# A change to a kernel

A Trainium2 kernel in raw Bass. Each change is traced through the code before it is run; then its result is given, and at the end why.

## The inputs

From the reference program:

~~~python
D_MODEL = 1024
BATCH = 1
SEQ = 512
DEPTH = 2
N_MIXERS = 2
N_NSA_LAYERS = (DEPTH + N_MIXERS - 1) // N_MIXERS
N_SSD_LAYERS = DEPTH // N_MIXERS
NSA_HEADS = 16
NSA_HEAD_DIM = 64
NSA_KV_GROUPS = 4
NSA_HEADS_PER_GROUP = NSA_HEADS // NSA_KV_GROUPS
COMP_BLOCK = 32
COMP_STRIDE = 16
COMP_HIDDEN = 256
SEL_BLOCK = 64
N_SELECT = 16
N_LOCAL_BLOCKS = 2
WINDOW = 512
N_BRANCHES = 3
WIN_Q_BLOCK = 128
SEL_Q_BLOCK = 16
NSA_Q_DIM = NSA_HEADS * NSA_HEAD_DIM
NSA_KV_DIM = NSA_KV_GROUPS * NSA_HEAD_DIM
NSA_PROJ_DIM = NSA_Q_DIM + 2 * N_BRANCHES * NSA_KV_DIM + NSA_HEADS * N_BRANCHES
SSD_EXPAND = 2
SSD_D_INNER = SSD_EXPAND * D_MODEL
SSD_HEAD_DIM = 64
SSD_HEADS = SSD_D_INNER // SSD_HEAD_DIM
SSD_GROUPS = 4
SSD_STATE = 128
SSD_CONV = 4
SSD_CHUNK = 128
SSD_CONV_DIM = SSD_D_INNER + 2 * SSD_GROUPS * SSD_STATE
SSD_PROJ_DIM = SSD_D_INNER + SSD_CONV_DIM + SSD_HEADS
FFN_HIDDEN = 2816
FFN_CONV = 3
RMS_EPS = 1e-6
NEG_INF = -1e30
SEL_FORCE = 1e9
DEPTH_2 = 1
CHUNK = 64
def setup_inputs(seed=0):
    out = dict(first_inputs(seed))
    for name, value in second_inputs(seed + 1).items():
        if name != "x":
            out[name + "_2"] = value
    return out
def setup_inputs(seed=0):
    import zlib
    import numpy as np
    out = dict(_drawn_inputs(seed))
    spreads = {}
    factors = {'ssd_conv_b': 3.601, 'ssd_d': 3.685, 'ada_b_2': 3.679, 'norm_gains_2': 8.0}
    for name, (base, spread) in spreads.items():
        noise = np.random.default_rng([zlib.crc32(name.encode()), seed]).standard_normal(out[name].shape)
        drawn = base * np.exp(spread * noise) if base else spread * noise
        out[name] = __import__('jax').numpy.asarray(drawn.astype(out[name].dtype))
    for name, factor in factors.items():
        out[name] = (out[name] * factor).astype(out[name].dtype)
    return out
~~~

## The kernel

This version passes the check below. Parts that the changes do not touch are left out, as marked.

~~~python
from contextlib import ExitStack
import numpy as np
import concourse.bass as bass
from concourse import mybir
F32 = mybir.dt.float32
F32R = mybir.dt.float32r
ALU = mybir.AluOpType
ACT = mybir.ActivationFunctionType
AX = mybir.AxisListType
P = 128
S = 512
NT = S // P
# ... lines 13 to 17 left out
HD = 64
NQ = 8
NC = (S - 32) // 16 + 1
SH = 32
CH = 24
DT_AT = CH
NZ = 16
# ... lines 25 to 31 left out
IN_RING = (0, 1, 6, 7, 2, 3)
# ... lines 33 to 37 left out
SLOTS = 4
# ... lines 39 to 47 left out
START, TILES, PARTS, FIRST = {}, {}, {}, {}
# ... lines 49 to 57 left out
    START[_name], TILES[_name], PARTS[_name], FIRST[_name] = len(PANELS), _n, _parts, _lead
# ... lines 59 to 88 left out
EV, MV = {}, {}
_n = 0
for _name, _k in [("NSA_IN", 17), ("UP1", 44), ("SSD_IN", 41), ("UP2", 44), ("CONV_IN", 24), ("UP3", 44)]:
    EV[_name] = _n
    _n += _k
MV = {_name: 8 * _n for _n, _name in enumerate(SEAMS)}
# ... lines 95 to 101 left out
HEAD, TAIL = 0, 1
# ... lines 103 to 161 left out
Q_PANEL = (11, 12, 13, 14, 17, 18, 19, 20)
K_PANEL = {9: (0, 0), 10: (1, 0), 15: (0, 1), 16: (1, 1)}
class Chain:
    def __init__(self, eng, sem):
        self.eng, self.sem, self.n, self.off = eng, sem, 0, 0
# ... lines 167 to 170 left out
    def wait(self, value=None):
        self.eng.wait_ge(self.sem, self.n + self.off if value is None else value)
def build(nc, w8, w22, xT, params, heads, w_cmp, w_ada, out):
    with ExitStack() as ctx:
        def sem(name):
            return ctx.enter_context(nc.semaphore(name))
        base = [16512]
        def sb(name, shape, dt=F32, at=None):
            size = 4 * int(np.prod(shape[1:]))
            size = (size + 31) // 32 * 32
            if at is None:
                at = base[0]
                base[0] += size
            assert at + size <= 229344, (name, at + size)
            t = nc.alloc_sbuf_tensor_at(name, shape, dt, offset=at)
            where[name] = at
            return t
        where = {}
# ... lines 189 to 193 left out
        ssum = sb("ssum", [P, S])
        sqr = sb("sqr", [P, 2, S])
        tmp = sb("tmp", [P, 2, S])
        ident = sb("ident", [P, P])
        ones = sb("ones", [P, P])
# ... lines 199 to 206 left out
        def at(kb):
            return arena + int(kb * 1024)
# ... lines 209 to 243 left out
        ptc = sb("ptc", [P, 2, 2, P], F32, where["ssum"])
        gt = sb("gt", [48, S], F32, where["tmp"])
        hg = sb("hg", [P, 2, 4, 32], F32, where["tmp"] + 2048)
# ... lines 247 to 249 left out
        cv = sb("cv", [P, CH, S], F32, at(32))
        zb = sb("zb", [P, NZ, S], F32, at(80))
        yhi = sb("yhi", [P, NZ, S], F32R, at(48))
        ylo = sb("ylo", [P, NZ, S], F32R, at(16))
# ... lines 254 to 267 stand in the diff
        dtk = sb("dtk", [P, NT, 2, SH], F32, at(126.25))
        acs = sb("acs", [P, 3, NT, SH], F32, at(122.25))
        gst = sb("gst", [P, 3, 4 * NT], F32, at(124))
        dw = sb("dw", [SH, 5, S], F32, at(102))
        cc = sb("cc", [P, KD, S], F32, at(32))
        cy = sb("cy", [P, KD, S], F32, at(48))
        yc_hi = sb("yc_hi", [P, KD, S], F32R, at(64))
        yc_lo = sb("yc_lo", [P, KD, S], F32R, at(80))
# ... lines 276 to 281 stand in the diff
        s_x = [sem(f"x_tile_landed{k}") for k in range(KD)]
        s_first = sem("first_half_panel_landed")
# ... lines 284 to 290 left out
        s_pe = sem("panels_multiplied")
        s_ev = sem("in_tiles_taken")
# ... lines 293 to 350 left out
        s_cv = sem("conv_silu_made")
# ... lines 352 to 354 left out
        s_dtk = sem("dt_kept")
        s_xtp = sem("x_turned")
        s_xd = sem("x_dt_made")
        s_bt = sem("b_kept")
        s_ac = sem("cumsums_made")
        s_acv = sem("cumsums_kept")
        s_dec = sem("decays_made")
# ... lines 362 to 372 stand in the diff
        s_gq = sem("group_squares_made")
        s_gs = sem("group_sums_made")
# ... lines 375 to 377 left out
        s_yk = sem("y_kept")
        s_st = sem("state_products")
        s_stk = sem("state_kept")
        s_out = sem("out_stored")
        def col(name, k=0, rows=P):
            c = COL[name] + k
# ... lines 384 to 390 stand in the diff
            t, qt = step_of(s)
            return x[:, t, qt * P:(qt + 1) * P]
# ... lines 393 to 413 left out
        def in_ring_left(before, name):
            last = {IN_RING[c % 6]: c for c in range(TILES[before])}
            return [[(s_ev, EV[before] + last[out_bank(name, t)] + 1)] for t in range(8)]
        def out_banks_left(name):
            last = {out_bank(name, t): t for t in range(8)}
# ... lines 419 to 424 left out
        def _(sp):
            sp.dma_start(par[:, 0:64], params[:, 0:64]).then_inc(s_gain, 16)
            def load(g):
                src, at_, off, nb = PANELS[g]
                if g >= RAWS:
                    sp.wait_ge(s_raw[g % RAWS], 16 * (g // RAWS))
                    sp.wait_ge(s_lo, g - RAWS + 1)
                panel_of = w8[at_] if src == "w8" else w22[at_][:, off * P:(off + nb) * P]
                sp.dma_start(raw[g % RAWS][:, 0:nb * P], panel_of).then_inc(s_raw[g % RAWS], 16)
            def load_ada(n):
                if n >= ADA_RING:
                    sp.wait_ge(s_ada_w[n % ADA_RING], 16 * (n // ADA_RING))
                    sp.wait_ge(s_ada_k, n - ADA_RING + 1)
                sp.dma_start(ada_w[:, n % ADA_RING, :], w_ada[n // KD, n % KD])\
# ... lines 439 to 444 stand in the diff
            for j in (3, 5, 7):
                load_tokens(j)
            for g, j in ((1, 3), (2, 5)):
                sp.wait_ge(s_x[j], 16)
                load(g)
            sp.wait_ge(s_x[KD - 1], 16)
# ... lines 451 to 458 stand in the diff
                        sp.wait_ge(s_pe, START[name])
                        for n in (2 * k, 2 * k + 1):
                            load_ada(KD * ADA_HALF * half + n)
            at_ = RES["DOWN3"]
            for j in range(KD):
                sp.wait_ge(s_h, at_ + j + 1)
                sp.dma_start(out[:, j, cols_of(HEAD)], h[:, j, cols_of(HEAD)]).then_inc(s_out, 16)
            for j in range(KD):
                if j % 2:
                    sp.wait_ge(s_hd, j // 2 + 1)
                else:
                    sp.wait_ge(s_h, at_ + KD + j // 2 + 1)
                sp.dma_start(out[:, j, cols_of(TAIL)], h[:, j, cols_of(TAIL)]).then_inc(s_out, 16)
            sp.wait_ge(s_out, 16 * 16)
        @block.gpsimd
        def _(pool):
            chain = Chain(pool, s_pool)
            chain(pool.memset(small[:, 30:31], 0.0))
            chain(pool.memset(ident[:, :], 0.0))
            chain(pool.memset(ones[:, :], 1.0))
            chain(pool.memset(mbig[:, :], 0.0))
            chain(pool.memset(mcmp[:, :, :], 0.0))
# ... lines 481 to 492 stand in the diff
                                     base=S - P, pattern=[[-1, S]], channel_multiplier=1))
            chain(pool.affine_select(out=mcmp[:, :, :], in_=mcmp[:, :, :], compare_op=ALU.is_ge, fill=NEG,
                                     base=-31, pattern=[[P, NT], [-16, NC]], channel_multiplier=1))
            chain(pool.affine_select(out=rowok[:, :], in_=rowok[:, :], compare_op=ALU.is_ge, fill=0.0,
                                     base=-31, pattern=[[0, 1]], channel_multiplier=1))
            chain.wait()
            pool.memset(eps, EPS).then_inc(s_const, 1)
            def add_update(name, half, js=range(KD)):
                for j in js:
                    pool.wait_ge(s_add, RES[name] + KD * half + j + 1)
                    hs = cols_of(half)
                    pool.tensor_tensor(h[:, j, hs], tmp[:, j % 2, hs], h[:, j, hs], ALU.add).then_inc(s_h, 1)
            pool.wait_ge(s_sq, 1)
            pool.memset(vz[:, :, :, :], 0.0).then_inc(s_vz, 1)
# ... lines 507 to 532 stand in the diff
            add_update("DOWN3", HEAD)
            add_update("DOWN3", TAIL, range(0, KD, 2))
        @block.tensor
        def _(pe):
            def token_sums(to, src, half, first, last):
                for t in tiles_of(half):
                    mm = pe.matmul(to[:, t:t + 1], src[:, t * P:(t + 1) * P], ones[:, 0:1],
                                   start=first and t == tiles_of(half)[0], stop=last, skip_group_check=True)
                return mm
            def sums_before(q):
# ... lines 543 to 545 left out
                token_sums(stat_ps, ssum, None, True, True).then_inc(s_stat, 1)
            def sums_after(q, half):
# ... lines 548 to 551 left out
                token_sums(stat_ps, sqr[:, 0, :], half, False, True).then_inc(s_stat, 1)
# ... lines 553 to 585 left out
            def project_in(name, q, freed, between=(), in_head=(), third=None):
                def tile_free(t):
                    pe.wait_ge(s_lo, panel(name, t) + 1)
                    if t >= 6:
                        pe.wait_ge(s_ev, EV[name] + t - 6 + 1)
                    else:
                        for sem_, value in freed[t]:
                            pe.wait_ge(sem_, value)
                def lead(half, tiles, hooks=()):
                    for kb in range(KD):
                        pe.wait_ge(s_xt, XT[name] + KD * half + kb + 1)
                        for t in tiles:
                            if kb == 0 and half == HEAD:
                                tile_free(t)
                            mm = product(in_bank(t), panel(name, t), kb, kb, kb == KD - 1, xhi, xlo, cols_of(half))
                            if half == TAIL and kb == KD - 1:
                                mm.then_inc(s_pe, 1)
                        for (tile, block_), extra in hooks:
                            if (tile, block_) == (tiles[-1], kb):
                                extra()
                first = 4 if third else 3
                lead(HEAD, (0, 1, 2), in_head)
                if third:
                    lead(HEAD, (3,), third)
                lead(TAIL, (0, 1, 2))
                if third:
                    lead(TAIL, (3,))
                for t in range(first, TILES[name]):
                    for (tile, _), extra in between:
                        if tile == t:
                            extra()
                    tile_free(t)
                    for kb in range(KD):
                        if q is not None and t == first and kb == KD - 1:
                            sums_before(q)
                        if q is not None and t == first + 1 and kb == KD // 2:
                            spread(q, None)
                        mm = product(in_bank(t), panel(name, t), kb, kb, kb == KD - 1, xhi, xlo)
                    mm.then_inc(s_pe, 1)
# ... lines 625 to 863 left out
            def tail_norm(q, name):
                return [((2, 1), step(sums_after, q, TAIL)), ((2, 3), step(spread_after, q, TAIL, name))]
            project_in("UP1", Q_F1_PRE, out_banks_left("NSA_OUT"), in_head=tail_norm(Q_NSA_POST, "NSA_OUT"))
            project_out("DOWN1", hid_hi, hid_lo, Q_F1_POST, in_ring_left("UP1", "DOWN1"), ada=0)
            def turn_dt():
                pe.wait_ge(s_dt, 8)
                for t in range(NT):
                    for r in range(2):
# ... lines 872 to 902 stand in the diff
                c, g = G // 4, G % 4
                tok = slice(c * P, (c + 1) * P)
                if G:
# ... lines 906 to 926 stand in the diff
                for v in range(2):
                    U = 2 * G + v
                    pe.wait_ge(s_w, U + 1)
                    if c:
                        pe.wait_ge(s_cx, U - 8 + 1)
# ... lines 932 to 947 stand in the diff
                          xdec[:, 8 * g:8 * g + 8, :].rearrange("p h d -> p (h d)"),
                          start=True, stop=True).then_inc(s_st, 1)
            def group_sums(G):
                c, g = G // 4, G % 4
                pe.wait_ge(s_gq, G + 1)
                for r in range(4):
                    mm = pe.matmul(stat_ps[:, 4 * g + c:4 * g + c + 1], tmp[:, 1, r * P:(r + 1) * P], ones[:, 0:1],
                                   start=r == 0, stop=r == 3)
                mm.then_inc(s_gs, 1)
            def spread_group(g):
                for t in range(NT):
                    mm = pe.matmul(bank[(0, 1, 4, 6)[g]][:, t * P:(t + 1) * P],
# ... lines 960 to 984 stand in the diff
                    turn_x(G + 2)
                    products_cb(G + 2)
                if c < NT - 1:
# ... lines 988 to 995 stand in the diff
            pe.wait_ge(s_yk, 4 * NT)
# ... lines 997 to 1001 left out
            project_out("SSD_OUT", yhi, ylo, Q_SSD_POST, [[]] * 4, between=[(4, last_sums), (8, last_spread)])
            project_in("UP2", Q_F2_PRE, out_banks_left("SSD_OUT"), in_head=tail_norm(Q_SSD_POST, "SSD_OUT"))
            def shifted_seam(q, post, out_name, in_name, hi, lo, freed, ada=None):
# ... lines 1005 to 1012 left out
                project_in(in_name, None, out_banks_left(out_name),
                           in_head=[((2, 0), step(spread_after, post, TAIL, out_name))]
# ... lines 1015 to 1024 left out
        def _(act):
# ... lines 1026 to 1237 left out
            st = START["SSD_IN"]
            def ssd_tap(c):
                act.wait_ge(s_ev, EV["SSD_IN"] + c + 1)
                if c > 1:
                    act.wait_ge(s_cv, c - 1)
                act.activation(cacc[:, c % 2, :], spad[:, 3:3 + S], ACT.Identity,
                               scale=col("ssd_w", 4 * c + 3), bias=col("ssd_b", c)).then_inc(s_tap, 1)
            def ssd_silu(c):
                if c > DT_AT:
                    act.wait_ge(s_ev, EV["SSD_IN"] + c + 1)
                    dst = zb[:, c - DT_AT - 1, :]
                else:
                    act.wait_ge(s_cacc, c + 1)
                    dst = cv[:, c, :]
                act.activation(dst, cacc[:, c % 2, :], ACT.Silu).then_inc(s_cv, 1)
            def softplus(part):
                if part == 0:
# ... lines 1255 to 1257 left out
                    act.activation(dw[:, 1, :], dw[:, 1, :], ACT.Exp, scale=-1.0).then_inc(s_dta, 1)
                    act.activation(hpar[:, 2:3], hpar[:, 1:2], ACT.Exp).then_inc(s_dta, 1)
# ... lines 1260 to 1265 stand in the diff
            stats_keep(Q_SSD_PRE)
            ssd_tap(0)
            for c in range(1, 41):
                if c > 2:
                    weight_hi(st + c + SLOTS)
                if c < DT_AT:
                    ssd_tap(c)
                    ssd_silu(c - 1)
                elif c == DT_AT:
                    ssd_silu(c - 1)
# ... lines 1276 to 1313 stand in the diff
                act.wait_ge(s_yk, G + 1)
                if G:
# ... lines 1316 to 1333 stand in the diff
                    group_square(G - 1)
            act.activation(small[:, 13:14], small[:, 12:13], ACT.Sqrt)
            group_square(4 * NT - 1)
            def group_roots(cols, sums):
                act.wait_ge(s_gs, sums)
                act.activation(gst[:, 1, cols], stat_ps[:, cols], ACT.Sqrt, scale=1.0 / (4 * P), bias=eps)\
                    .then_inc(s_gr, 1)
            group_roots(slice(0, 12), 4 * NT - 1)
            for j in range(NZ):
# ... lines 1343 to 1345 left out
                act.activation(yhi[:, j, :], zb[:, j, :], ACT.Copy).then_inc(s_xh, 1)
# ... lines 1347 to 1350 left out
            def shifted_seam(before, name, m, post, q, shift):
# ... lines 1352 to 1358 left out
                def operand(half, j):
                    act.wait_ge(s_hid, MADE[name] + KD * half + j + 1)
                    act.activation(xhi[:, j, cols_of(half)], tmp[:, j % 2, cols_of(half)], ACT.Identity,
                                   bias=mod[:, shift * KD + j:shift * KD + j + 1]).then_inc(s_xh, 1)
# ... lines 1363 to 1408 left out
        def _(dve):
            chain = Chain(dve, s_dve)
            def weight_lo(g):
                if g >= TOTAL:
                    return
                n = PANELS[g][3] * P
                dve.wait_ge(s_hi, g + 1)
                dve.tensor_tensor(wlo[g % SLOTS][:, 0:n], raw[g % RAWS][:, 0:n],
                                  whi[g % SLOTS][:, 0:n].bitcast(F32), ALU.subtract).then_inc(s_lo, 1)
# ... lines 1418 to 1775 left out
            def ssd_convolve(c):
                dve.wait_ge(s_tap, 44 + c + 1)
                for tap in (2, 1, 0):
                    ins = dve.scalar_tensor_tensor(
# ... lines 1780 to 1787 left out
            def softplus(part):
# ... lines 1789 to 1793 left out
                elif part == 1:
                    dve.wait_ge(s_dta, 3)
                    dve.tensor_scalar(dw[:, 2, :], dw[:, 1, :], 1.0, None, ALU.add).then_inc(s_dt, 1)
                    dve.wait_ge(s_dt, 2)
                    chain(dve.tensor_scalar(dw[:, 4, :], dw[:, 2, :], 1.0, 1e-30, ALU.subtract, ALU.max))
                elif part == 2:
                    chain.wait()
                    chain(dve.reciprocal(dw[:, 4, :], dw[:, 4, :]))
                    chain.wait()
                    dve.tensor_tensor(dw[:, 4, :], dw[:, 4, :], dw[:, 1, :], ALU.mult).then_inc(s_dt, 1)
                else:
# ... lines 1805 to 1808 left out
                    chain.wait()
                    dve.tensor_tensor(dw[:, 2, :], dw[:, 2, :], dw[:, 1, :], ALU.mult).then_inc(s_dt, 1)
                    dve.wait_ge(s_dt, 4)
                    dve.tensor_tensor(dw[:, 3, :], dw[:, 3, :], dw[:, 2, :], ALU.add).then_inc(s_dt, 1)
                    dve.wait_ge(s_dt, 5)
                    dve.scalar_tensor_tensor(out=dtt[:, 0, :], in0=dw[:, 0, :], scalar=0.0, in1=dw[:, 3, :],
                                             op0=ALU.max, op1=ALU.add).then_inc(s_dt, 1)
# ... lines 1816 to 1821 stand in the diff
            dve.wait_ge(s_rb, KEPT[Q_SSD_PRE])
            for c in range(41):
                if c == DT_AT + 9:
                    dve.wait_ge(s_dtp, 1)
                    dve.tensor_copy(dtk[:, :, :, :].rearrange("p t r h -> p (t r h)"), bank[5][:, 0:NT * 2 * SH])\
# ... lines 1827 to 1832 stand in the diff
                    chain.wait()
                    dve.tensor_tensor(acs[:, 1, :, :], acs[:, 2, :, :], acs[:, 0, :, :], ALU.subtract)\
                        .then_inc(s_acv, 1)
                if c == DT_AT:
                    dve.wait_ge(s_pe, st + c + 1)
                    dve.tensor_tensor(dw[:, 0, :], in_bank(c)[0:SH, :], rstd_b[0:SH, :], ALU.mult)\
# ... lines 1839 to 1913 stand in the diff
                    .then_inc(s_xt, 1)
            def inverse_roots(cols, roots):
                dve.wait_ge(s_gr, roots)
                dve.reciprocal(gst[:, 2, cols], gst[:, 1, cols]).then_inc(s_gn, 1)
            inverse_roots(slice(0, 12), 1)
            for j in range(NZ):
                g = j // 4
                if j == 8:
                    inverse_roots(slice(12, 16), 2)
# ... lines 1923 to 1936 left out
            def shifted_seam(before, m, post, post_gain, name, q, f):
# ... lines 1938 to 1940 left out
                def modulate(half, j):
                    tok = cols_of(half)
# ... lines 1943 to 2126 left out
        args.append(nc.dram_tensor(name, arrays[name].shape, F32, kind="ExternalInput").ap())
# ... lines 2128 to 2131 left out
~~~

## The check

Each version is built for the chip and then run in the instruction-level simulator with its race detector on. The run must end, and the outputs must be finite and agree with the reference within bounds. A version can fail by a data race, a semaphore race, a deadlock, NaN or inf, wrong values, a read of memory that it has not written, or a refusal by the build. The simulator fills memory that was never written with NaN and refuses most reads of bytes that still belong to an earlier tile.

## Change 1, to the kernel above

~~~diff
--- before.py
+++ after.py
@@ -254,14 +254,16 @@
         xdt = sb("xdt", [P, SH, HD], F32, at(0))
         xdec = sb("xdec", [P, SH, HD], F32, at(8))
         state = sb("state", [P, SH, HD], F32, at(16))
-        btoks = [sb("btok0", [P, 4, P], F32, at(24)), sb("btok1", [P, 4, P], F32, where["tmp"])]
+        btoks = [sb("btok0", [P, 4, P], F32, where["tmp"]), sb("btok1", [P, 4, P], F32, at(24))]
         ebuf = sb("ebuf", [P, 2, S], F32, at(26))
         usum = sb("usum", [P, P], F32, at(129.25))
-        after = sb("after", [P, P], F32, at(129.75))
-        vbuf = [sb("vbuf0", [P, S], F32, where["ssum"]), sb("vbuf1", [P, S], F32, at(127.25)),
-                sb("vbuf2", [P, S], F32, at(124.25)), sb("vbuf3", [P, S], F32, at(120))]
-        cbuf = sb("cbuf", [P, 2, P], F32, at(31))
-        xbuf = sb("xbuf", [P, 4, S], F32, at(112))
+        cbuf = [sb("cbuf0", [P, P], F32, at(129.75)), sb("cbuf1", [P, P], F32, at(31))]
+        rowb = [sb("row0", [P, S], F32, at(112)), sb("row1", [P, S], F32, at(114)),
+                sb("row2", [P, S], F32, at(116)), sb("row3", [P, S], F32, where["ssum"])]
+        xbuf = [sb("xbuf0", [P, S], F32, at(118.25)), sb("xbuf1", [P, S], F32, at(120.25)),
+                sb("xbuf2", [P, S], F32, at(124.25)), sb("xbuf3", [P, S], F32, at(127.25))]
+        cum_t = sb("cum_t", [SH, NT, P], F32, at(127.25))
+        exp_t = sb("exp_t", [SH, NT, P], F32, at(124.25))
         spad = sb("spad", [P, UP], F32, at(116))
         cacc = sb("cacc", [P, 2, S], F32, at(118.25))
         dtt = sb("dtt", [SH, 2, S], F32, at(122.25))
@@ -276,6 +278,8 @@
         m_conv = sb("m_conv", [P, KD, S], F32, at(96))
         cpad = sb("cpad", [P, UP], F32, at(112))
         cyt = sb("cyt", [P, 2, S], F32, at(115))
+        cum_rows = nc.dram_tensor("cum_rows", (NT, SH, P), F32, kind="Internal").ap()
+        exp_rows = nc.dram_tensor("exp_rows", (NT, SH, P), F32, kind="Internal").ap()
         bank = [ctx.enter_context(nc.psum_tensor(f"bank{k}", [P, 512], F32)) for k in range(8)]
         stat_ps, bc_ps = bank[5], bank[4]
         s_raw = [sem(f"raw_landed{k}") for k in range(RAWS)]
@@ -362,11 +366,14 @@
         s_xdec = sem("x_decayed")
         s_cb = sem("cb_made")
         s_cbk = sem("cb_kept")
-        s_lb = sem("segments_made")
-        s_vm = sem("segment_terms_made")
-        s_lx = sem("cumsums_spread_ones")
+        s_rows = sem("cumsum_rows_kept")
+        s_erows = sem("cumsum_row_exps")
+        s_stored = sem("cumsum_rows_stored")
+        s_row = [sem(f"cumsum_row_spread{k}") for k in range(4)]
+        s_xrow = [sem(f"exp_row_spread{k}") for k in range(4)]
+        s_sm = sem("states_decayed")
+        s_rl = sem("segments_clamped")
         s_ee = sem("segment_exps")
-        s_xe = sem("spread_exps")
         s_w = sem("ssd_weights_made")
         s_cx = sem("c_scaled")
         s_y = sem("y_made")
@@ -384,7 +391,13 @@
             return par[0:rows, c:c + 1]
         block = ctx.enter_context(nc.Block())
         def segs(U):
-            return (ebuf, sqr)[U // 2 % 2][:, U % 2, :]
+            if U // 2 == 1:
+                return xbuf[U][:, :]
+            return (ebuf if U // 2 % 2 == 0 and U >= 2 else sqr)[:, U % 2, :]
+        def y_bank(G):
+            return bank[3 - G % 2]
+        def turned_x(G):
+            return bank[(4, 0)[G % 2]]
         def turn_bank(n):
             return bank[4 + n % 2]
         def quarter(x, s):
@@ -439,6 +452,26 @@
                     .then_inc(s_ada_w[n % ADA_RING], 16)
             def load_tokens(j):
                 sp.dma_start(h[:, j, :], xT[:, j, :]).then_inc(s_x[j], 16)
+            def store_rows(rows, tile, made, n):
+                sp.wait_ge(made, 1)
+                sp.dma_start(rows.rearrange("c h t -> h c t"), tile[:, :, :]).then_inc(s_stored, 16)
+                sp.wait_ge(s_stored, 16 * n)
+            def row_of(rows, U):
+                return rows[U // 8, 4 * (U % 8):4 * (U % 8) + 4, :].rearrange("h t -> (h t)")\
+                    .unsqueeze(0).to_broadcast([P, S])
+            def spread_row(U):
+                if U >= 4:
+                    sp.wait_ge(s_rl, U - 3)
+                sp.dma_start(rowb[U % 4][:, :], row_of(cum_rows, U)).then_inc(s_row[U % 4], 16)
+            def spread_exp_row(U):
+                sp.wait_ge(s_y, U - 3)
+                sp.dma_start(xbuf[U % 4][:, :], row_of(exp_rows, U)).then_inc(s_xrow[U % 4], 16)
+            def scan_rows(first, last):
+                for U in range(first, last):
+                    if U < 8 * NT:
+                        spread_row(U)
+                    if U >= 10:
+                        spread_exp_row(U - 2)
             sp.dma_start(raw[0][:, 0:D // 2], w8[0][:, 0:D // 2]).then_inc(s_first, 16)
             load_tokens(1)
             sp.dma_start(raw[0][:, D // 2:D], w8[0][:, D // 2:D]).then_inc(s_raw[0], 16)
@@ -451,8 +484,19 @@
             sp.dma_start(par[:, 64:NPAR], params[:, 64:NPAR]).then_inc(s_in, 16)
             sp.dma_start(hpar[:, 0:2], heads).then_inc(s_in, 16)
             sp.dma_start(pos_t[:, :], params[:, NPAR:NPAR + NPOS]).then_inc(s_in, 16)
+            scan_at = START["SSD_OUT"]
             for g in range(RAWS, TOTAL):
                 load(g)
+                if g == scan_at + 2:
+                    store_rows(cum_rows, cum_t, s_rows, 1)
+                    scan_rows(0, 4)
+                if g == scan_at + 4:
+                    store_rows(exp_rows, exp_t, s_erows, 2)
+                    scan_rows(4, 8)
+                if g == scan_at + 5:
+                    scan_rows(8, 12)
+                if g == scan_at + 6:
+                    scan_rows(12, 8 * NT + 2)
                 for half, name in enumerate(("DOWN1", "DOWN2")):
                     k = g - START[name] - 7
                     if 0 <= k < 16:
@@ -481,12 +525,9 @@
             chain(pool.memset(rowok[:, :], 1.0))
             chain(pool.memset(pcmp[:, :, :, :, :], 0.0))
             chain(pool.memset(usum[:, :], 1.0))
-            chain(pool.memset(after[:, :], 1.0))
             chain.wait()
             chain(pool.affine_select(out=usum[:, :], in_=usum[:, :], compare_op=ALU.is_ge, fill=0.0,
                                      base=0, pattern=[[1, P]], channel_multiplier=-1))
-            chain(pool.affine_select(out=after[:, :], in_=after[:, :], compare_op=ALU.is_ge, fill=0.0,
-                                     base=-1, pattern=[[-1, P]], channel_multiplier=1))
             chain(pool.affine_select(out=ident[:, :], in_=ident[:, :], compare_op=ALU.not_equal, fill=1.0,
                                      base=0, pattern=[[-1, P]], channel_multiplier=1))
             chain(pool.affine_select(out=mbig[:, :], in_=mbig[:, :], compare_op=ALU.is_ge, fill=NEG,
@@ -507,26 +548,33 @@
             for name in ("NSA_OUT", "DOWN1"):
                 add_update(name, HEAD)
                 add_update(name, TAIL)
-            for n in range(-1, 4 * NT):
-                c, g = (n + 1) // 4, (n + 1) % 4
-                if c >= NT:
-                    continue
-                if c < NT - 1:
-                    pool.wait_ge(s_xd, n + 2)
-                    pool.wait_ge(s_dec, 1)
-                    if c:
-                        pool.wait_ge(s_st, n - 2)
-                    hs = slice(8 * g, 8 * g + 8)
-                    pool.tensor_tensor(xdec[:, hs, :], xdt[:, hs, :],
-                                       acs[:, 1, c, hs].unsqueeze(2).to_broadcast([P, 8, HD]),
-                                       ALU.mult).then_inc(s_xdec, 1)
+            def decay_state(G):
+                c, hs = G // 4, slice(8 * (G % 4), 8 * (G % 4) + 8)
+                pool.wait_ge(s_y, 2 * G + 2)
+                pool.wait_ge(s_stk, G - 4 + 1)
+                pool.tensor_tensor(state[:, hs, :], state[:, hs, :],
+                                   acs[:, 2, c, hs].unsqueeze(2).to_broadcast([P, 8, HD]),
+                                   ALU.mult).then_inc(s_sm, 1)
+            def decay_x(G):
+                c, hs = G // 4, slice(8 * (G % 4), 8 * (G % 4) + 8)
+                pool.wait_ge(s_xd, G + 1)
                 if c:
-                    tok = slice(c * P, (c + 1) * P)
-                    for U in (2 * n + 2, 2 * n + 3):
-                        pool.wait_ge(s_xe, U - 8 + 1)
-                        b = xbuf[:, U % 4, :].rearrange("p (a l) -> p a l", a=4)
-                        pool.tensor_tensor(b, b, cv[:, 4 + g, tok].unsqueeze(1).to_broadcast([P, 4, P]),
-                                           ALU.mult).then_inc(s_cx, 1)
+                    pool.wait_ge(s_st, G - 4 + 1)
+                pool.tensor_tensor(xdec[:, hs, :], xdt[:, hs, :],
+                                   acs[:, 1, c, hs].unsqueeze(2).to_broadcast([P, 8, HD]),
+                                   ALU.mult).then_inc(s_xdec, 1)
+            pool.wait_ge(s_dec, 1)
+            for G in range(4 * NT):
+                c, g = G // 4, G % 4
+                for U in (2 * G, 2 * G + 1) if c else ():
+                    pool.wait_ge(s_xrow[U % 4], 16 * ((U - 8) // 4 + 1))
+                    b = xbuf[U % 4][:, :].rearrange("p (a l) -> p a l", a=4)
+                    pool.tensor_tensor(b, b, cv[:, 4 + g, c * P:(c + 1) * P].unsqueeze(1).to_broadcast([P, 4, P]),
+                                       ALU.mult).then_inc(s_cx, 1)
+                if G < 4 * (NT - 1):
+                    decay_x(G)
+                if 4 <= G - 1 < 4 * (NT - 1):
+                    decay_state(G - 1)
             for name in ("SSD_OUT", "DOWN2", "CONV_OUT"):
                 add_update(name, HEAD)
                 add_update(name, TAIL)
@@ -872,31 +920,33 @@
                         mm = pe.transpose(bank[5][:, (2 * t + r) * SH:(2 * t + r + 1) * SH],
                                           dtt[:, r, t * P:(t + 1) * P], ident[0:SH, 0:SH])
                 mm.then_inc(s_dtp, 1)
-            def cumulate():
+            def cumulate_rows():
                 pe.wait_ge(s_dtk, 1)
                 for c in range(NT):
-                    dta = dtk[:, c, 1, :]
-                    pe.matmul(bank[5][:, c * SH:(c + 1) * SH], usum[:, :], dta, start=True, stop=True)
-                    mm = pe.matmul(bank[5][:, (NT + c) * SH:(NT + c + 1) * SH], ones[:, :], dta, start=True, stop=True)
+                    mm = pe.matmul(bank[5][0:SH, c * P:(c + 1) * P], dtk[:, c, 1, :], usum[:, :],
+                                   start=True, stop=True)
+                mm.then_inc(s_ac, 1)
+            def cumulate():
+                pe.wait_ge(s_rows, 1)
+                for c in range(NT):
+                    pe.transpose(bank[5][:, c * SH:(c + 1) * SH], cum_t[:, c, :], ident[0:SH, 0:SH])
+                    mm = pe.matmul(bank[5][:, (NT + c) * SH:(NT + c + 1) * SH], ones[:, :], dtk[:, c, 1, :],
+                                   start=True, stop=True)
                 mm.then_inc(s_ac, 1)
             modulated_kept = [[(s_mod, ADA_HALF)] if b == 6 else left
                               for b, left in zip(IN_RING, out_banks_left("DOWN1"))]
-            project_in("SSD_IN", Q_SSD_PRE, modulated_kept, in_head=tail_norm(Q_F1_POST, "DOWN1"),
-                       between=[((DT_AT + 8, 0), turn_dt), ((DT_AT + 11, 0), cumulate)])
             def turn_b(c):
                 if c:
-                    pe.wait_ge(s_xd, 4 * c)
+                    pe.wait_ge(s_bt, c)
                 for g in range(4):
-                    mm = pe.transpose(bank[4][:, g * P:(g + 1) * P], cv[:, g, c * P:(c + 1) * P], ident[:, :])
+                    mm = pe.transpose(bank[1][:, g * P:(g + 1) * P], cv[:, g, c * P:(c + 1) * P], ident[:, :])
                 mm.then_inc(s_xtp, 1)
             def turn_x(G):
                 c, g = G // 4, G % 4
-                if g == 0 and c < NT - 1:
-                    pe.wait_ge(s_bt, c + 1)
-                elif G:
-                    pe.wait_ge(s_xd, G)
+                if G >= 2:
+                    pe.wait_ge(s_xd, G - 1)
                 for k in range(4):
-                    mm = pe.transpose(bank[4][:, k * P:(k + 1) * P],
+                    mm = pe.transpose(turned_x(G)[:, k * P:(k + 1) * P],
                                       cv[:, 8 + 4 * g + k, c * P:(c + 1) * P], ident[:, :])
                 mm.then_inc(s_xtp, 1)
             def products_cb(G):
@@ -906,21 +956,8 @@
                     pe.wait_ge(s_cbk, G)
                 pe.matmul(bank[6][:, 0:P], cv[:, g, tok], cv[:, 4 + g, tok], start=True, stop=True)\
                     .then_inc(s_cb, 1)
-            def segments(G):
-                for U in (2 * G, 2 * G + 1):
-                    pe.wait_ge(s_vm, U + 1)
-                    if U >= 10:
-                        pe.wait_ge(s_xe, U - 2 - 8 + 1)
-                    elif U >= 2:
-                        pe.wait_ge(s_ee, U - 1)
-                    pe.matmul(bank[U % 2][:, :], after[:, :], vbuf[U % 4][:, :], start=True, stop=True).then_inc(s_lb, 1)
-            def spread_cumsums(G):
-                for U in (2 * G, 2 * G + 1):
-                    pe.wait_ge(s_ee, U + 1)
-                    pe.matmul(bank[U % 2][:, :], ones[:, :], vbuf[U % 4][:, :], start=True, stop=True).then_inc(s_lx, 1)
             def outputs(G):
                 c, g = G // 4, G % 4
-                yb = 2 + g % 2
                 pe.wait_ge(s_xd, G + 1)
                 if G >= 2:
                     pe.wait_ge(s_yk, G - 1)
@@ -932,16 +969,17 @@
                         pe.wait_ge(s_stk, 4 * (c - 1) + g + 1)
                     for k in range(4):
                         hd = 8 * g + 4 * v + k
-                        o = bank[yb][(hd % 2) * HD:(hd % 2 + 1) * HD, (hd // 2 % 4) * P:(hd // 2 % 4 + 1) * P]
+                        o = y_bank(G)[(hd % 2) * HD:(hd % 2 + 1) * HD, (hd // 2 % 4) * P:(hd // 2 % 4 + 1) * P]
                         mm = pe.matmul(o, xdt[:, hd, :], segs(U)[:, k * P:(k + 1) * P],
                                        start=True, stop=c == 0, skip_group_check=True)
                         if c:
-                            mm = pe.matmul(o, state[:, hd, :], xbuf[:, U % 4, k * P:(k + 1) * P],
+                            mm = pe.matmul(o, state[:, hd, :], xbuf[U % 4][:, k * P:(k + 1) * P],
                                            start=False, stop=True, skip_group_check=True)
                     mm.then_inc(s_y, 1)
             def states(G):
                 c, g = G // 4, G % 4
                 pe.wait_ge(s_xdec, G + 1)
+                pe.wait_ge(s_bt, c + 1)
                 if G:
                     pe.wait_ge(s_stk, G)
                 pe.matmul(bank[7][:, :], btoks[c % 2][:, g, :],
@@ -960,25 +998,26 @@
                                    gst[:, 2, 4 * g + t:4 * g + t + 1].to_broadcast([P, P]), ident[:, :],
                                    start=True, stop=True)
                 mm.then_inc(s_gb, 1)
-            pe.wait_ge(s_cv, 24)
-            turn_b(0)
-            pe.wait_ge(s_ev, EV["UP2"])
-            segments(0)
-            turn_x(0)
-            products_cb(0)
+            def scan_ahead():
+                pe.wait_ge(s_cv, 24)
+                pe.wait_ge(s_ev, EV["SSD_IN"] + 39)
+                turn_b(0)
+                turn_x(0)
+                products_cb(0)
+                turn_x(1)
+            project_in("SSD_IN", Q_SSD_PRE, modulated_kept, in_head=tail_norm(Q_F1_POST, "DOWN1"),
+                       between=[((DT_AT + 8, 0), turn_dt), ((DT_AT + 11, 0), cumulate_rows),
+                                ((DT_AT + 13, 0), cumulate), ((40, 0), scan_ahead)])
             products_cb(1)
-            turn_x(1)
             for G in range(4 * NT):
                 c, g = G // 4, G % 4
-                if G + 1 < 4 * NT:
-                    segments(G + 1)
                 if G >= 2:
                     if G == 2:
                         pe.wait_ge(s_acv, 1)
                     group_sums(G - 2)
                 outputs(G)
-                if G + 1 < 4 * NT and G + 1 >= 4:
-                    spread_cumsums(G + 1)
+                if G == 0:
+                    pe.wait_ge(s_ev, EV["UP2"])
                 if G + 2 < 4 * NT:
                     if g == 2 and c + 1 < NT - 1:
                         turn_b(c + 1)
@@ -988,8 +1027,6 @@
                     states(G)
             group_sums(4 * NT - 2)
             pe.wait_ge(s_gn, 1)
-            pe.wait_ge(s_xe, 8 * (NT - 1))
-            pe.wait_ge(s_ee, 8 * NT)
             pe.wait_ge(s_xd, 4 * NT)
             for g in range(3):
                 spread_group(g)
@@ -1260,6 +1297,32 @@
                 elif part == 2:
                     act.wait_ge(s_dt, 2)
                     act.activation(dw[:, 3, :], dw[:, 2, :], ACT.Ln).then_inc(s_dta, 1)
+            def segment_exps(G):
+                c, g = G // 4, G % 4
+                if G == 1:
+                    act.wait_ge(s_stored, 32)
+                elif G == 2:
+                    act.wait_ge(s_pe, START["SSD_OUT"])
+                for U in (2 * G, 2 * G + 1):
+                    act.wait_ge(s_row[U % 4], 16 * (U // 4 + 1))
+                    if G == 3:
+                        act.wait_ge(s_y, U - 5)
+                    elif G > 3:
+                        act.wait_ge(s_y, U - 3)
+                    for k in range(4):
+                        hd = 4 * (U % 8) + k
+                        ins = act.activation(segs(U)[:, k * P:(k + 1) * P], rowb[U % 4][:, k * P:(k + 1) * P],
+                                             ACT.Relu, scale=-1.0, bias=acs[:, 0, c, hd:hd + 1])
+                    ins.then_inc(s_rl, 1)
+                for U in (2 * G, 2 * G + 1):
+                    act.wait_ge(s_rl, U + 1)
+                    act.activation(segs(U), segs(U), ACT.Exp, scale=-1.0).then_inc(s_ee, 1)
+            def first_exps():
+                act.wait_ge(s_acv, 1)
+                act.activation(exp_t[:, :, :], cum_t[:, :, :], ACT.Exp).then_inc(s_erows, 1)
+                segment_exps(0)
+                act.activation(acs[:, 1:3, :, :], acs[:, 1:3, :, :], ACT.Exp).then_inc(s_dec, 1)
+                segment_exps(1)
             weight_hi(st + SLOTS + 1)
             stats_root(Q_SSD_PRE)
             weight_hi(st + SLOTS + 2)
@@ -1276,38 +1339,13 @@
                 else:
                     ssd_silu(c)
                     softplus(c - DT_AT - 1)
-            act.wait_ge(s_acv, 1)
-            act.activation(acs[:, 1:3, :, :], acs[:, 1:3, :, :], ACT.Exp).then_inc(s_dec, 1)
-            def terms(G):
-                c, g = G // 4, G % 4
-                for v in range(2):
-                    U = 2 * G + v
-                    if U >= 12:
-                        act.wait_ge(s_lx, U - 4 - 8 + 1)
-                    elif U >= 4:
-                        act.wait_ge(s_lb, U - 4 + 1)
-                    for k in range(4):
-                        hd = 8 * g + 4 * v + k
-                        ins = act.activation(vbuf[U % 4][:, k * P:(k + 1) * P], usum[:, :], ACT.Copy,
-                                             scale=dtk[:, c, 1, hd:hd + 1])
-                    ins.then_inc(s_vm, 1)
-            def segment_exps(G):
-                for U in (2 * G, 2 * G + 1):
-                    act.wait_ge(s_lb, U + 1)
-                    if U >= 4:
-                        act.wait_ge(s_y, U - 3)
-                    act.activation(segs(U), bank[U % 2][:, :], ACT.Exp).then_inc(s_ee, 1)
-            def cumsum_exps(G):
-                for U in (2 * G, 2 * G + 1):
-                    act.wait_ge(s_lx, U - 8 + 1)
-                    if U - 8 >= 4:
-                        act.wait_ge(s_y, U - 3)
-                    act.activation(xbuf[:, U % 4, :], bank[U % 2][:, :], ACT.Exp).then_inc(s_xe, 1)
+                    if c == 38:
+                        first_exps()
             def keep_b(c):
                 act.wait_ge(s_xtp, 5 * c + 1)
                 if c >= 2:
                     act.wait_ge(s_st, 4 * (c - 1))
-                act.activation(btoks[c % 2][:, :, :].rearrange("p g n -> p (g n)"), bank[4][:, :], ACT.Copy)\
+                act.activation(btoks[c % 2][:, :, :].rearrange("p g n -> p (g n)"), bank[1][:, :], ACT.Copy)\
                     .then_inc(s_bt, 1)
             def group_square(G):
                 c, g = G // 4, G % 4
@@ -1316,18 +1354,11 @@
                     act.wait_ge(s_gs, G)
                 act.activation(tmp[:, 1, :].rearrange("p (r l) -> p r l", r=4),
                                zb[:, 4 * g:4 * g + 4, c * P:(c + 1) * P], ACT.Square).then_inc(s_gq, 1)
-            terms(0)
             keep_b(0)
-            segment_exps(0)
-            terms(1)
             for G in range(4 * NT):
                 c, g = G // 4, G % 4
-                if G + 1 < 4 * NT:
+                if 2 <= G + 1 < 4 * NT:
                     segment_exps(G + 1)
-                if G + 2 < 4 * NT:
-                    terms(G + 2)
-                if G + 1 < 4 * NT and G + 1 >= 4:
-                    cumsum_exps(G + 1)
                 if g == 2 and c + 1 < NT - 1:
                     keep_b(c + 1)
                 if G >= 1:
@@ -1816,6 +1847,48 @@
                     dve.tensor_scalar(hpar[:, 3:4], hpar[:, 2:3], -1.0, None, ALU.mult).then_inc(s_dt, 1)
                     dve.wait_ge(s_dt, 7)
                     dve.tensor_scalar(dtt[:, 1, :], dtt[:, 0, :], hpar[:, 3:4], None, ALU.mult).then_inc(s_dt, 1)
+            def x_dt(G):
+                c, k = G // 4, G % 4
+                dve.wait_ge(s_xtp, G + 1 + min(c + 1, NT - 1))
+                if c:
+                    dve.wait_ge(s_y, 2 * (G - 4) + 2)
+                    dve.wait_ge(s_xdec, G - 4 + 1)
+                dve.tensor_tensor(xdt[:, 8 * k:8 * k + 8, :], turned_x(G)[:, :].rearrange("p (h d) -> p h d", h=8),
+                                  dtk[:, c, 0, 8 * k:8 * k + 8].unsqueeze(2).to_broadcast([P, 8, HD]),
+                                  ALU.mult).then_inc(s_xd, 1)
+            def causal_cb(G):
+                dve.wait_ge(s_cb, G + 1)
+                dve.tensor_tensor(cbuf[G % 2][:, :], bank[6][:, 0:P], usum[:, :], ALU.mult).then_inc(s_cbk, 1)
+            def weights(G):
+                dve.wait_ge(s_cbk, G + 1)
+                for v in range(2):
+                    U = 2 * G + v
+                    dve.wait_ge(s_ee, U + 1)
+                    b = segs(U).rearrange("p (a l) -> p a l", a=4)
+                    dve.tensor_tensor(b, b, cbuf[G % 2][:, :].unsqueeze(1).to_broadcast([P, 4, P]), ALU.mult)\
+                        .then_inc(s_w, 1)
+            def gated(G):
+                c, g = G // 4, G % 4
+                tok = slice(c * P, (c + 1) * P)
+                dve.wait_ge(s_y, 2 * G + 2)
+                for r in range(4):
+                    x_ = cv[:, 8 + 4 * g + r, tok]
+                    chain(dve.scalar_tensor_tensor(
+                        out=x_, in0=x_, scalar=col("dskip", 4 * g + r), in1=y_bank(G)[:, r * P:(r + 1) * P],
+                        op0=ALU.mult, op1=ALU.add))
+                chain.wait()
+                dve.tensor_tensor(zb[:, 4 * g:4 * g + 4, tok], zb[:, 4 * g:4 * g + 4, tok],
+                                  cv[:, 8 + 4 * g:12 + 4 * g, tok], ALU.mult).then_inc(s_yk, 1)
+            def keep_state(G):
+                c, g = G // 4, G % 4
+                dve.wait_ge(s_st, G + 1)
+                hs = slice(8 * g, 8 * g + 8)
+                pr = bank[7][:, :].rearrange("p (h d) -> p h d", h=8)
+                if c == 0:
+                    dve.tensor_copy(state[:, hs, :], pr).then_inc(s_stk, 1)
+                else:
+                    dve.wait_ge(s_sm, G - 4 + 1)
+                    dve.tensor_tensor(state[:, hs, :], state[:, hs, :], pr, ALU.add).then_inc(s_stk, 1)
             weight_lo(st + SLOTS + 1)
             stats(Q_SSD_PRE)
             weight_lo(st + SLOTS + 2)
@@ -1827,6 +1900,10 @@
                         .then_inc(s_dtk, 1)
                 if c == DT_AT + 12:
                     dve.wait_ge(s_ac, 1)
+                    dve.tensor_copy(cum_t[:, :, :].rearrange("h c t -> h (c t)"), bank[5][0:SH, :])\
+                        .then_inc(s_rows, 1)
+                if c == DT_AT + 14:
+                    dve.wait_ge(s_ac, 2)
                     sums = bank[5][:, 0:2 * NT * SH].rearrange("p (a c h) -> p a c h", a=2, c=NT)
                     chain(dve.tensor_copy(acs[:, 0, :, :], sums[:, 0, :, :]))
                     chain(dve.tensor_copy(acs[:, 2, :, :], sums[:, 1, :, :]))
@@ -1839,75 +1916,35 @@
                         .then_inc(s_ev, 1)
                     weight_lo(st + c + SLOTS)
                     continue
+                if c == 40:
+                    dve.wait_ge(s_pe, st + c + 1)
+                    x_dt(0)
                 ssd_evacuate(c)
-                if c > 2:
+                if c == 39:
+                    causal_cb(0)
+                    weights(0)
+                if 2 < c < 39:
                     weight_lo(st + c + SLOTS)
                 if c < DT_AT:
                     ssd_convolve(c)
                 elif c < DT_AT + 5:
                     softplus(c - DT_AT - 1)
-            def x_dt(G):
-                c, k = G // 4, G % 4
-                dve.wait_ge(s_xtp, G + 1 + min(c + 1, NT - 1))
-                if c:
-                    dve.wait_ge(s_y, 2 * (G - 4) + 2)
-                    dve.wait_ge(s_xdec, G - 4 + 1)
-                dve.tensor_tensor(xdt[:, 8 * k:8 * k + 8, :], bank[4][:, :].rearrange("p (h d) -> p h d", h=8),
-                                  dtk[:, c, 0, 8 * k:8 * k + 8].unsqueeze(2).to_broadcast([P, 8, HD]),
-                                  ALU.mult).then_inc(s_xd, 1)
-            def causal_cb(G):
-                dve.wait_ge(s_cb, G + 1)
-                dve.tensor_tensor(cbuf[:, G % 2, :], bank[6][:, 0:P], usum[:, :], ALU.mult).then_inc(s_cbk, 1)
-            def weights(G):
-                dve.wait_ge(s_cbk, G + 1)
-                for v in range(2):
-                    U = 2 * G + v
-                    dve.wait_ge(s_ee, U + 1)
-                    b = segs(U).rearrange("p (a l) -> p a l", a=4)
-                    dve.tensor_tensor(b, b, cbuf[:, G % 2, :].unsqueeze(1).to_broadcast([P, 4, P]), ALU.mult)\
-                        .then_inc(s_w, 1)
-            def gated(G):
-                c, g = G // 4, G % 4
-                tok = slice(c * P, (c + 1) * P)
-                dve.wait_ge(s_y, 2 * G + 2)
-                for r in range(4):
-                    x_ = cv[:, 8 + 4 * g + r, tok]
-                    chain(dve.scalar_tensor_tensor(
-                        out=x_, in0=x_, scalar=col("dskip", 4 * g + r), in1=bank[2 + g % 2][:, r * P:(r + 1) * P],
-                        op0=ALU.mult, op1=ALU.add))
-                chain.wait()
-                dve.tensor_tensor(zb[:, 4 * g:4 * g + 4, tok], zb[:, 4 * g:4 * g + 4, tok],
-                                  cv[:, 8 + 4 * g:12 + 4 * g, tok], ALU.mult).then_inc(s_yk, 1)
-            def keep_state(G):
-                c, g = G // 4, G % 4
-                dve.wait_ge(s_st, G + 1)
-                hs = slice(8 * g, 8 * g + 8)
-                pr = bank[7][:, :].rearrange("p (h d) -> p h d", h=8)
-                if c == 0:
-                    dve.tensor_copy(state[:, hs, :], pr).then_inc(s_stk, 1)
-                else:
-                    chain(dve.tensor_tensor(state[:, hs, :], state[:, hs, :],
-                                            acs[:, 2, c, hs].unsqueeze(2).to_broadcast([P, 8, HD]), ALU.mult))
-                    chain.wait()
-                    dve.tensor_tensor(state[:, hs, :], state[:, hs, :], pr, ALU.add).then_inc(s_stk, 1)
-            dve.wait_ge(s_dtk, 1)
-            x_dt(0)
-            causal_cb(0)
             causal_cb(1)
-            weights(0)
+            weights(1)
             x_dt(1)
+            weight_lo(st + 39 + SLOTS)
+            weight_lo(st + 40 + SLOTS)
             dve.wait_ge(s_cv, 40)
-            dve.wait_ge(s_dec, 1)
             for G in range(4 * NT):
                 c, g = G // 4, G % 4
-                if G + 1 < 4 * NT:
+                if 2 <= G + 1 < 4 * NT:
                     weights(G + 1)
+                if 0 <= G - 1 < 4 * (NT - 1):
+                    keep_state(G - 1)
                 gated(G)
                 if G + 2 < 4 * NT:
                     x_dt(G + 2)
                     causal_cb(G + 2)
-                if c < NT - 1:
-                    keep_state(G)
             def y_lo(j):
                 dve.wait_ge(s_xh, XT["SSD_OUT"] + j + 1)
                 dve.tensor_tensor(ylo[:, j, :], zb[:, j, :], yhi[:, j, :].bitcast(F32), ALU.subtract)\
~~~

### Trace

1. Hunks in order.
   - Buffers: `btoks` swap places. `after`, `vbuf` and the old `xbuf` go. `cbuf` is split; `rowb`, `xbuf0..3`, `cum_t` and `exp_t` are new.
   - DRAM `cum_rows` and `exp_rows`; new semaphores; new `segs`, `y_bank`, `turned_x`.
   - SP: stores and broadcasts of rows, hooked at panels `scan_at+2,+4,+5,+6`.
   - Pool: `after` goes; `decay_state` is new and the loop is reordered.
   - PE: `cumulate_rows`, `cumulate`, `scan_ahead`; `turn_b` moves to bank 1, `turn_x` to banks 4/0; `segments` and `spread_cumsums` go.
   - ACT: Relu/Exp pairs and `first_exps` at c=38; `terms` and `cumsum_exps` go.
   - DVE: helpers move up, early work comes at c=39 and 40, `keep_state` is one trip late.

2. Mathematics. `usum[s,t]` is 1 for t>=s, so `cumulate_rows` gives cum[h,t] in `bank[5][0:SH,...]`, 4*128 = 512 columns, one bank. The transposes give the same numbers as columns. `Relu(scale=-1, bias=acs0)` gives max(cum[s]-cum[l],0), and Exp with scale -1 gives exp(cum[l]-cum[s]) for l>=s, because the increments are negative. For l<s it gives 1, which `cbuf`'s `usum` mask removes. `exp_t` is exp(cum), at most 1. There is no overflow.

3. Addresses in KiB of the arena. `acs` 122.25-123.75, `gst` 124-124.19, `xbuf2`/`exp_t` 124.25-126.25, `dtk` 126.25-127.25, `xbuf3`/`cum_t` 127.25-129.25, `usum` 129.25-129.75, `cbuf0` 129.75-130.25. Rows 0..2 take 112-118, after `zb` and `dw` end at 112. `row2` lies on `spad`, used only for c<24. `xbuf0/1` lie exactly on `cacc` 118.25-122.25. `ebuf` is 26-30, `cbuf1` 31-31.5. Nothing overlaps except the intended aliases. Residents of hidden lines cannot be checked.

4. Does `segs(2)`=`xbuf[2]` overwrite `exp_t` during its store? ACT does `wait_ge(s_stored, 32)` at G==1, and SP issues the second store only after waiting for 16. The transposes' reads of `cum_t` precede `s_acv`, which ACT waits for. Both aliases are released before the write.

5. Can that wait deadlock at c=38? Panels 0, 1, 2 are loaded before `range(RAWS, TOTAL)`, so RAWS is 3. With 41 tiles, `scan_at` = st+41. Load scan_at+4 needs `s_lo` of panel scan_at+1 = st+42. ACT makes its hi half at the head of c=38, and DVE makes the lo half at c=38 after evacuating tile 38. PE reaches tile 38 since `cumulate` (before 37) needs only `s_rows` from DVE at c=36. The second store needs `s_erows`, issued just before. All are met.

6. The first store sits after load scan_at+2, which needs the lo half of st+40 (DVE c=36). Its `s_rows` comes at the head of c=36 from `s_ac` 1 (PE before tile 35). No cycle.

7. DVE c=39 waits for `s_cb` 1, and PE gives it in `scan_ahead` before tile 40, after `s_ev` EV+39. That needs only tile 38 evacuated. Tile 39's product is already made. `weights(0)` needs `s_ee` 1, 2, from rows 0, 1. At c=40 `x_dt(0)` needs `s_xtp` 2, and turn_b plus turn_x(0) give 2. Lo panels st+43, st+44 are made after `weights(1)`, which needs rows 2, 3 and `s_stored` 32, all before load scan_at+5. That load waits for lo st+43, and the next for st+44. The chain advances.

8. Banks at `scan_ahead`. The ring gives tile 36→0, 37→1, 38→6, 39→7, 40→2, 35→3. `s_ev` EV+39 frees 0, 1, 6 and 3. `outputs(0)` writes bank 3. `outputs(1)` writes bank 2 and `states(0)` bank 7, both after `s_ev, EV["UP2"]`. Bank 5 is reused by `cumulate` after `s_rows`, and by `group_sums` after `s_acv`. No two engines meet in a bank.

9. Is x_dt(0) writing `xdt` at 0-8 too early over the operands? DVE first does `wait_ge(s_pe, st + c + 1)` with c=40, so every product is done. `ebuf` is first used at U=4, after ACT's `s_pe, START["SSD_OUT"]`. `cbuf1`, `xdec` and `state` all come later than these.

10. `s_xtp` counts: b0=1, x0=2, x1=3, x2=4, x3=5, b1=6, x4=7, b2=11, x8=12, x12=16. `x_dt` asks 4→7, 8→12, 12→16, and `keep_b` asks 6 and 11. They agree. `turn_x(G)` waits for `s_xd` G-1, the reader of its bank two groups back. `turn_b(c)` waits for `s_bt` c.

11. `segs` reuse: G 0 sqr, 1 xbuf, 2 ebuf, 3 sqr, 4 ebuf, 5 sqr. G=3 waits for `s_y` 1 and 2, the readers U=0, 1. U=8 waits for 5, the reader U=4. Relu and Exp in place on one engine are separated by `wait_ge(s_rl, U + 1)`.

12. Rows. `spread_row(U)` waits for `s_rl` U-3, the Relu of U-4. `spread_exp_row(U)` waits for `s_y` U-3, the reader of that slot. For U=8, `s_y` 5 also implies ACT finished SiLU 40 on `cacc`. For U=10 it is 7, past the reader U=2 of `xbuf[2]`. Each slot has its own semaphore, and two DMAs on one slot are separated by a wait on the first, so the Trainium skill's warning in "DMA: Bandwidth & Descriptors" about a shared semaphore in flight does not bite. DRAM reads follow the store's full 16, as that page demands for dependent DMAs. The last calls U=32, 33 issue exp rows 30, 31.

13. Pool. `decay_state(G)` waits for `s_y` 2G+2 (state read) and `s_stk` G-3; `keep_state(G)` waits for `s_sm` G-3. For G=4: `s_sm` 1, correct; for G=11: 8, the last of eight. Does this cycle? At DVE trip 12, `keep_state(11)` needs pool trip 12, which first scales units 24, 25. SP needs `s_y` 21, 22 and `s_rl` 24 for those, from outputs(10) and segment_exps(11), both earlier. It closes. `states(G)` needs `s_stk` G from DVE trip G, which needs `s_ee` 2G+4, that is `s_y` 2G at most.

14. Removed waits. `dve.wait_ge(s_dtk, 1)` before `x_dt(0)` is gone, yet DVE waited for `s_ac` 1, and PE produced that only after `s_dtk` 1. DVE's `s_dec` is replaced by pool's, since only pool now reads the decays. PE's `s_xe` and `s_ee` ends guarded banks 0/1. Now bank 0 is covered by `s_xd` 16, and bank 1 by `s_bt` 3 in `states(8)`.

15. Legality. Pool touches only SBUF. The transposes are [32,128] to [128,32] with a 32x32 identity. The stores have shape [32,4,128] on both sides, and the broadcast source repeats, which is allowed. Thirteen semaphores come and four go; the total is not printed, but the named ones stay below the 256 on the core, of which some are reserved.

16. Precision. Segment sums become differences of cumsums, both from identical fp32 values. The error grows with cumsum size but looks modest; the bounds are not printed.

17. Weighing: no fault was found. The riskiest new access is ACT's write of `xbuf[2]` and `xbuf[3]` over `exp_t` and `cum_t`, closed by `act.wait_ge(s_stored, 32)`. The forecast is a pass, with leftover risk in hidden residents of 112-118 and in rounding.

Verdict before the run: it passes the check (chance of passing: 82 in 100).

### Result

The version passed the check. It also gave the right result on a Trainium2 chip.

## Why change 1 passed

A near version failed with a data race:

~~~text
RaceCondition: Single-core race (core 0)
READ(btok0_118) without proper synchronization with prior op WRITE(btok0_118) which is Activation instruction #714, but this READ is only synchronized with Activation instructions through #699.
Prior Instruction I-15135 : ACT Activation wait:S[x_turned]>=1 out=[dt.float32@btok0_118_set:[[512, 128], [1, 512]]] in=[dt.float32@bank1_set:[[512, 128], [1, 512]], 0, 1, 0] func=ActivationFunctionType.Copy  update:S[b_kept]++1
[cut]
~~~

From that version to this one:

~~~diff
--- before.py
+++ after.py
@@ -980,4 +980,5 @@
                 c, g = G // 4, G % 4
                 pe.wait_ge(s_xdec, G + 1)
+                pe.wait_ge(s_bt, c + 1)
                 if G:
                     pe.wait_ge(s_stk, G)
~~~

The weakest place is `btoks`. ACT fills it in `keep_b`, and PE reads it in `states(G)` as the stationary operand. The old code ordered this through `turn_x`, where PE ran `pe.wait_ge(s_bt, c + 1)` at `g == 0` because both transposes used bank 4. Change 1 moves `turn_b` to bank 1 and drops that wait.

On the path to `states(0)`, PE's other waits after `scan_ahead` are for `s_lo` (tile 40's panel), `s_cbk`, `s_xd`, `s_w`, `s_xdec` and `s_ev`, the last of these at `EV["UP2"]`, the end of the SSD_IN evacuation. None needs `keep_b(0)`, which ACT issues only after its SSD_IN loop. The added `pe.wait_ge(s_bt, c + 1)` requires `s_bt` 1 before PE reads btok0.

The near version lacks only that line. Its message names a READ of btok0 against the ACT Copy from bank1 that waits for x_turned>=1 and increments b_kept, which is `keep_b(0)`. The reader was ordered with ACT only through #699, short of #714. The message does not print the reading instruction; it is likely the matmul of `states(0)`. The deciding rule is in the message and the code: a cross-engine read needs a wait that covers its producer. The Trainium skill's architecture page likewise says engines run in parallel and synchronize only through semaphores.

The trace in hindsight. The forecast was right, but no step tested the hazard that the near version shows. Step 14 lists removed waits and leaves out `pe.wait_ge(s_bt, c + 1)` of `turn_x`. It uses "`s_bt` 3 in `states(8)`" only to free bank 1, never to order the write and read of `btoks`. Step 17 names another access as the riskiest.

The recounted values in steps 4 to 15 hold: panel st+42, EV+39, `s_xtp` 16, `s_sm` 8, thirteen semaphores against four. Step 3 rests on left-out lines for other residents of the arena, step 5 infers RAWS from the loads, and step 16 guessed at the bounds. The pass settles those doubts for the checked inputs, and the chip run gave the right result.

To carry over. When transposes that shared a PSUM bank are given separate banks and a wait on the copy out of that bank is dropped, check whether that wait also ordered the copy's SBUF output before a later matmul, and find the wait that now covers it.
